# A change to a kernel

A Trainium2 kernel in raw Bass. Each change is traced through the code before it is run; then its result is given, and at the end why.

## The inputs

From the reference program:

~~~python
D_MODEL = 1024
BATCH = 1
SEQ = 512
DEPTH = 2
CHUNK = 64
HEAD_DIM = 64
ROPE_THETA = 10000.0
EPS = 1e-6
NEG = -1e30
SWA_WINDOW = 128
SWA_CHUNKS = SWA_WINDOW // CHUNK
SWA_Q_HEADS = 8
SWA_KV_HEADS = 2
SWA_GROUP = SWA_Q_HEADS // SWA_KV_HEADS
SWA_WIDTH = SWA_Q_HEADS * HEAD_DIM
SWA_KV_WIDTH = SWA_KV_HEADS * HEAD_DIM
SSM_WIDTH = 256
SSM_GROUP_CH = 16
SSM_GROUPS = SSM_WIDTH // SSM_GROUP_CH
SSM_STATE = 64
SSM_DT_MIN = 1e-3
SSM_DT_MAX = 1e-1
FOX_HEADS = 4
FOX_WIDTH = FOX_HEADS * HEAD_DIM
FOX_BLOCK = 128
MIX_WIDTH = SWA_WIDTH + SSM_WIDTH + FOX_WIDTH
D_FF = 2816
IN_SIZES = (SWA_WIDTH, SWA_KV_WIDTH, SWA_KV_WIDTH, SSM_WIDTH, FOX_WIDTH, FOX_WIDTH, FOX_WIDTH, FOX_HEADS)
IN_WIDTH = sum(IN_SIZES)
IN_SPLITS = tuple(int(s) for s in np.cumsum(IN_SIZES)[:-1])
MIX_SPLITS = (SWA_WIDTH, SWA_WIDTH + SSM_WIDTH)
kernel_name = "hymba_swa_s5_fox_macaron_trunk"
~~~

The reference program's inputs, by name, type and shape:

~~~text
x: float32 [1, 512, 1024]
norm_gains: float32 [2, 6, 1024]
ffn1_gate: float32 [2, 1024, 2816]
ffn1_up: float32 [2, 1024, 2816]
ffn1_down: float32 [2, 2816, 1024]
w_in: float32 [2, 1024, 1796]
swa_sinks: float32 [2, 8]
ssm_lambda_re: float32 [2, 16, 64]
ssm_lambda_im: float32 [2, 16, 64]
ssm_log_dt: float32 [2, 16]
ssm_b_re: float32 [2, 16, 64, 16]
ssm_b_im: float32 [2, 16, 64, 16]
ssm_c_re: float32 [2, 16, 16, 64]
ssm_c_im: float32 [2, 16, 16, 64]
ssm_d: float32 [2, 256]
ssm_glu_w: float32 [2, 256, 256]
ssm_glu_b: float32 [2, 256]
fox_f_bias: float32 [2, 4]
mix_norm_gain: float32 [2, 1024]
w_out: float32 [2, 1024, 1024]
ffn2_gate: float32 [2, 1024, 2816]
ffn2_up: float32 [2, 1024, 2816]
ffn2_down: float32 [2, 2816, 1024]
~~~

## The kernel

This version passes the check below. Parts that the changes do not touch are left out, as marked.

~~~python
from contextlib import ExitStack
import numpy as np
import concourse.bass as bass
from concourse import mybir
F32 = mybir.dt.float32
F32R = mybir.dt.float32r
BF16 = mybir.dt.bfloat16
I32 = mybir.dt.int32
ALU = mybir.AluOpType
ACT = mybir.ActivationFunctionType
AX = mybir.AxisListType
P = 128
SEQ = 512
# ... lines 14 to 19 left out
KH = KF // 2
TOK = SEQ // P
HD = 64
SWA_HEADS, FOX_HEADS = 8, 4
SWA_PAIRS, FOX_PAIRS = SWA_HEADS // 2, FOX_HEADS // 2
# ... lines 25 to 29 left out
SCALE = HD ** -0.5
# ... lines 31 to 63 left out
STAGE_GAIN = (0, 2, 4)
# ... lines 65 to 78 left out
N_SWA = SWA_PAIRS * GROUPS_OF_CHUNKS
ITEMS = [("swa", j, None, g, None) for j in range(SWA_PAIRS) for g in range(GROUPS_OF_CHUNKS)]
ITEMS += [("fox", j, 2 * j + a, i, list(range(i + 1))) for j in range(FOX_HEADS // 2) for i in range(TOK) for a in range(2)]
N_ITEMS = len(ITEMS)
N_PAIRS = SWA_PAIRS + FOX_PAIRS
def units_of(m):
    return (m, 1) if m < TILE["fc"] else (m, 2) if m == TILE["fc"] else (m + 1, 1)
def bank_of(m):
    if m in IN_BANK0:
        return 0, IN_BANK0.index(m)
    if m in IN_BANK1:
        return 1, IN_BANK1.index(m)
    return {2: 2, 3: 3, 4: 5, 5: 6, TILE["kc0"]: 7, TILE["qc1"]: 6}[m], None
# ... lines 92 to 105 left out
def ahead(s, i):
    pi = s % 3
    half = pi == 1 and i in (2, 3)
    slot = in_slot(i) if pi == 1 else gu_slot(i, s)
    since = ((6, 3, 4, 5, 6, 7, 7) if pi == 1 else (5, 4, 6, 5, 5, 7) if pi else (2, 4, 4, 5, 6, 6) if s else (2, 4, 3, 4, 4, 3))[i]
    return (s // 3) * U_LAYER + STAGE_UNIT[pi] + i, slot, KD // 2 * (half and i == 3), KD // 2 if half and i == 2 else KD, since
def n_first(s):
    return 5 if s % 3 == 1 else 4
def last_item(pr):
    return (pr + 1) * GROUPS_OF_CHUNKS if pr < SWA_PAIRS else N_SWA + (pr - SWA_PAIRS + 1) * 2 * TOK
# ... lines 116 to 140 left out
def build(nc, x, norm_gains, ffn1_gate, ffn1_up, ffn1_down, w_in, swa_sinks, lam_re, lam_im, log_dt,
# ... lines 142 to 148 left out
    with ExitStack() as ctx:
        def sb(name, shape, dt=F32):
            return ctx.enter_context(nc.sbuf_tensor(name, shape, dt))
        def sem(name):
            return ctx.enter_context(nc.semaphore(name))
        hT = sb("hT", [P, KD, SEQ])
        with ExitStack() as alias:
            hrow = alias.enter_context(nc.sbuf_tensor("hrow", [P, KD, SEQ], F32))
# ... lines 157 to 166 left out
        sig = sb("sig", [P, 2, SEQ])
        full = sb("full", [P, 2, SEQ])
        sq = sb("sq", [P, 2, SEQ])
# ... lines 170 to 179 left out
        sinks = sb("sinks", [P, DEPTH, SWA_PAIRS])
        nsinks = sb("nsinks", [P, DEPTH, SWA_PAIRS])
# ... lines 182 to 188 left out
        rrow = sb("rrow", [P, TOK])
# ... lines 190 to 193 left out
        with ExitStack() as alias:
            alias.enter_context(nc.sbuf_tensor("par_head", [P, 8, SEQ], F32))
            par = alias.enter_context(nc.sbuf_tensor("par", [P, 2, SEQ], F32))
            maskf = alias.enter_context(nc.sbuf_tensor("maskf", [P, K_COS - K_CAUSAL], F32))
            alias.enter_context(nc.sbuf_tensor("par_rest", [P, 12 * SEQ - (K_COS - K_CAUSAL)], F32))
            xrow = alias.enter_context(nc.sbuf_tensor("xrow", [P, KD, SEQ], F32))
        with ExitStack() as setup:
            def at(name, shape):
                return setup.enter_context(nc.sbuf_tensor(name, shape, F32))
# ... lines 203 to 223 left out
        qa = sb("qa", [P, SWA_PAIRS, SEQ])
# ... lines 225 to 237 left out
        va = sb("va", [P, TOK, P])
        vc = sb("vc", [P, FOX_PAIRS, TOK, P])
        vT = sb("vT", [P, SEQ])
        cosr = sb("cosr", [P, 2, SEQ])
# ... lines 242 to 257 left out
        gelu_tiles = [(sig[:, 0, :], sig[:, 1, :]), (rot[:, 0, :], rot[:, 1, :])]
        branch_r = [hst[:, 0, :], hst[:, 1, :], gst[:, 0, :]]
        ps = [ctx.enter_context(nc.psum_tensor(f"ps{b}", [P, SEQ], F32)) for b in range(8)]
# ... lines 261 to 284 left out
        yv = sem("gained_output_ready")
# ... lines 286 to 311 left out
        dve_c = sem("vector_step")
# ... lines 313 to 348 left out
        swp = sem("swapped_halves_ready")
        qk_rdy = sem("rotated_tile_ready")
# ... lines 351 to 381 left out
        s_hcopy = sem("residual_rows_copied")
        s_row = sem("output_rows_transposed")
        s_rowc = sem("output_rows_ready")
        s_out = sem("output_stored")
# ... lines 386 to 395 left out
        def _(sp):
            x_rows = xrow[:, :, :].rearrange("p (t a) n -> p t a n", t=TOK)
            def x_quarter(i):
                sp.dma_start(x_rows[:, :, i // 2, i % 2 * 2 * P:(i % 2 + 1) * 2 * P],
                             x[0].rearrange("(t p) d -> p t d", p=P)[:, :, i * 2 * P:(i + 1) * 2 * P]).then_inc(s_in2[i], 16)
            sp.dma_start(ident[:, :], const[:, K_ID:K_ID + P]).then_inc(s_in, 16)
            x_quarter(0)
            def late_params():
                sp.dma_start(par[R_LRE:R_LRE + 16, 1, 0:P],
                             lam_re.rearrange("l (t g) s -> (l t) (g s)", g=2)).then_inc(s_par, 16)
                sp.dma_start(par[R_LIM:R_LIM + 16, 1, 0:P],
                             lam_im.rearrange("l (t g) s -> (l t) (g s)", g=2)).then_inc(s_par, 16)
                sp.dma_start(par[R_LDT:R_LDT + 16, 1, P:P + 2],
                             log_dt.rearrange("l (t g) -> (l t) g", g=2)).then_inc(s_par, 16)
                sp.dma_start(par[R_B:R_B + 16, 1, 0:P], mix_gain.rearrange("l (k p) -> (l k) p", p=P)).then_inc(s_par, 16)
                sp.dma_start(par[R_B + 16:R_C, 1, 0:P], glu_b.rearrange("l (k p) -> (l k) p", p=P)).then_inc(s_par, 16)
                sp.dma_start(maskf[:, :], const[:, K_CAUSAL:K_COS]).then_inc(s_par, 16)
            def load(n, slot, dst, src):
                sp.wait_ge(w_split, n + 1)
                sp.sem_inc(sp_gate, 1)
                sp.dma_start(dst, src).then_inc(landed[slot], 16)
            def columns(w, l, c0):
                return w[bass.ds(l, 1), :, c0].rearrange("a (k p) f -> p (a k) f", p=P)
            def ffn_loads(l, base_gu, base_down, gate, up, down):
# ... lines 420 to 424 left out
                            x_quarter(1)
                    x_quarter(2)
                    x_quarter(3)
                    late_params()
                with sp.Fori(1 if first else 0, KF // 2) as j:
                    for i in range(4):
                        load(l * U_LAYER + j * 4 + base_gu + i, i, raw[:, i, 0:KD, :],
                             columns((gate, up)[i % 2], l, bass.ds(j * (2 * P) + (i // 2) * P, P)))
                with sp.Fori(0, KD // 2) as j:
                    for i in range(4):
                        rows = slice((i % 2) * KH * P, (i % 2 + 1) * KH * P)
                        load(l * U_LAYER + j * 4 + base_down + i, i, raw[:, i, :, :],
                             down[bass.ds(l, 1), rows, bass.ds(j * (2 * P) + (i // 2) * P, P)]
                             .rearrange("a (k p) f -> p (a k) f", p=P))
            def mixer_params(l):
                sp.wait_ge(y_used, l * (3 * KD) + KD + 2)
                sp.dma_start(view2(cosr[:, :, :]), const[:, K_COS:K_ALL]).then_inc(m_load, 16)
                sp.dma_start(gluw[:, :, :], glu_w[bass.ds(l, 1)].rearrange("a (k p) n -> p (a k) n", p=P)).then_inc(m_load, 16)
            for l in range(DEPTH):
                ffn_loads(l, U_GU1, U_DOWN1, ffn1_gate, ffn1_up, ffn1_down)
                for m, (_, c0) in enumerate(COLS):
                    u0, nu = units_of(m)
                    nk = KD // nu
                    if u0 == 7:
                        mixer_params(l)
                    for h in range(nu):
                        u = u0 + h
                        load(l * U_LAYER + U_IN + u, u % 4, raw[:, u % 4, 0:nk, :],
                             w_in[bass.ds(l, 1), h * nk * P:(h + 1) * nk * P, c0:c0 + P]
                             .rearrange("a (k p) f -> p (a k) f", p=P))
                with sp.Fori(0, N_OUT // 4) as j:
                    for i in range(4):
                        load(l * U_LAYER + j * 4 + U_OUT + i, i, raw[:, i, 0:KD, :],
                             columns(w_out, l, bass.ds(j * (4 * P) + i * P, P)))
                ffn_loads(l, U_GU2, U_DOWN2, ffn2_gate, ffn2_up, ffn2_down)
            for t in range(TOK):
                sp.wait_ge(s_rowc, 2 * t + 2)
                sp.dma_start(out[0, t * P:(t + 1) * P, :],
                             hrow[:, 2 * t:2 * t + 2, :].rearrange("p a n -> p (a n)")).then_inc(s_out, 16)
            sp.wait_ge(s_out, 16 * TOK)
        @block.tensor
        def _(pe):
            pe.sem_inc(unit_done, SPLIT_SLOTS)
            pe.wait_ge(dve_c, 1)
            for _ in range(SPIN_START):
                pe.matmul(ps[0][:, 0:P], ones[:, :], ones[:, :], start=True, stop=True, skip_group_check=True)
            def turn_x(k):
                if k % 2 == 0:
                    pe.wait_ge(s_in2[k // 2], 16)
                if k >= 4:
                    pe.wait_ge(h_new, k - 3)
                for t in range(TOK):
                    mm = pe.transpose(ps[4 + k % 4][:, t * P:(t + 1) * P],
                                      xrow[:, 2 * t + k // 4, (k % 4) * P:(k % 4 + 1) * P], ident[:, :])
                mm.then_inc(s_xt, 1)
            def turn_params():
                pe.wait_ge(s_set, 1)
                pe.wait_ge(h_new, 7)
                pe.transpose(ps[PARAM_BANK][:, 0:R_C], par[0:R_C, 1, 0:P], ident[0:R_C, 0:R_C]).then_inc(s_set2, 1)
            pe.wait_ge(s_in, 16 * 2)
            pe.transpose(ps[3][:, 0:96], par[0:96, 0, 0:P], ident[0:96, 0:96]).then_inc(s_set2, 1)
            for _ in range(SPIN_X[0]):
                pe.matmul(ps[2][:, 0:P], ones[:, :], ones[:, :], start=True, stop=True, skip_group_check=True)
            for k in range(2):
                turn_x(k)
            for _ in range(SPIN_X[1]):
                pe.matmul(ps[2][:, 0:P], ones[:, :], ones[:, :], start=True, stop=True, skip_group_check=True)
            def three(bank, slot, kw, kx, first, last):
                pe.matmul(bank, w_tile(True, slot, kw), xh[:, kx, :], start=first, stop=False)
                pe.matmul(bank, w_tile(True, slot, kw), xl[:, kx, :], start=False, stop=False)
                return pe.matmul(bank, w_tile(False, slot, kw), xh[:, kx, :], start=False, stop=last)
            def unit_x(n, slot, bank, k0=0, nk=KD, between=None):
                pe.wait_ge(w_split, n + RAW_SLOTS + 1)
                for k in range(nk):
                    if k == 3 and between is not None:
# ... lines 500 to 502 left out
            def first_four(cols, xn, s):
                seen = set()
                order = FIRST if s else FIRST0
                if s:
                    for cols_h in (FIRST_HALF, SECOND_HALF):
                        first = cols_h is FIRST_HALF
                        for k in range(HALVED):
# ... lines 510 to 513 left out
                            for u in ALL4:
                                if u not in seen:
                                    seen.add(u)
# ... lines 517 to 531 left out
                for step, (ks, us_) in enumerate(order):
# ... lines 533 to 537 left out
                    for u in us_:
                        if u not in seen:
                            seen.add(u)
# ... lines 541 to 566 left out
            def post_sum_first(s):
                pe.wait_ge(sq_h0, s + 1)
                pe.matmul(ps[POST_BANK][:, FIRST_HALF], ones[:, :], sq[:, 1, FIRST_HALF], start=False, stop=True,
                          skip_group_check=True).then_inc(post_h0, 1)
            def post_sum_second(s):
                pe.wait_ge(sq_rdy, s * KD + KD)
                pe.matmul(ps[POST_BANK][:, SECOND_HALF], ones[:, :], sq[:, 1, SECOND_HALF], start=False, stop=True,
# ... lines 574 to 669 left out
                        for k in range(KH):
                            f = (i % 2) * KH + k
                            pe.matmul(bank, wh[:, slot, k, :], Hh[:, f, :], start=(f == 0), stop=False)
                            pe.matmul(bank, wh[:, slot, k, :], Hl[:, f, :], start=False, stop=False)
                            mm = pe.matmul(bank, wl[:, slot, k, :], Hh[:, f, :], start=False, stop=(f == KF - 1))
                        mm.then_inc(unit_done, 1)
                last = l == DEPTH - 1 and f_ffn == 1
                down_pair(0, True)
                if last:
                    residual_rows((0, 1))
                    down_pair(1, False)
                    residual_rows((2, 3))
                with pe.Fori(2 if last else 1, KD // 2 if last else KD // 2 - 1) as j:
                    down_pair(j, False)
                if last:
                    output_rows(l * (3 * KD) + d_base)
                else:
                    down_pair(KD // 2 - 1, False, True)
            def residual_rows(ts):
                pe.wait_ge(h_new, DEPTH * 3 * KD)
                pe.wait_ge(gu_free, DEPTH * 2 * KF + 2)
                for t in ts:
                    if t >= 2:
                        pe.wait_ge(s_hcopy, 2 * t - 2)
                    for half in range(2):
                        for k in range(4):
                            mm = pe.transpose(ps[2 * (t % 2) + half][:, k * P:(k + 1) * P],
                                              hT[:, 4 * half + k, t * P:(t + 1) * P], ident[:, :])
                        mm.then_inc(s_hrow, 1)
            def output_rows(dn):
                def turn_y(t, half):
                    for k in range(4):
                        mm = pe.transpose(ps[ROW_BANK[t][half]][:, k * P:(k + 1) * P],
                                          yF[:, 4 * half + k, t * P:(t + 1) * P], ident[:, :])
                    mm.then_inc(s_row, 1)
                pe.wait_ge(s_hcopy, 2 * TOK)
                pe.wait_ge(yv, dn + 4)
                for t in range(3):
                    turn_y(t, 0)
                pe.wait_ge(y_used, dn + KD + 1)
                for t in range(TOK):
                    pe.matmul(ps[POST_BANK][:, t:t + 1], acc[:, t * P:(t + 1) * P], ones[:, 0:1],
                              start=(t == 0), stop=False, skip_group_check=True)
                pe.wait_ge(sq_rdy, dn + KD)
                for t in range(TOK):
                    mm = pe.matmul(ps[POST_BANK][:, t:t + 1], sq[:, 1, t * P:(t + 1) * P], ones[:, 0:1],
                                   start=False, stop=True, skip_group_check=True)
                mm.then_inc(post_sum, 1)
                pe.wait_ge(y_used, dn + KD + 2)
                for t in range(3):
                    turn_y(t, 1)
                turn_y(3, 0)
                pe.wait_ge(post_r, 3 * DEPTH)
                turn_y(3, 1)
            def mixer(l):
                base = l * U_LAYER + U_IN
                def bank_free(m):
                    b, place = bank_of(m)
                    if place is not None:
                        pe.wait_ge(proj_free[b], l * len((IN_BANK0, IN_BANK1)[b]) + place + 1)
                def project(m, between=None):
                    b, place = bank_of(m)
                    bank_free(m)
                    u0, nu = units_of(m)
                    for h in range(nu):
                        unit_x(base + u0 + h, in_slot(u0 + h), ps[b][:, :], h * (KD // nu), KD // nu, between)
                def project_part(m, q0, q1):
                    b, place = bank_of(m)
                    u = units_of(m)[0]
                    if q0 == 0:
                        bank_free(m)
                        if m == TILE["kc0"]:
                            pe.wait_ge(y0_rdy, l * 2 + 2)
                        if m == TILE["qc1"]:
                            pe.wait_ge(v_rdy, l * 3 + 2)
                        pe.wait_ge(w_split, base + u + RAW_SLOTS + 1)
                    for k in range(q0 * (KD // 4), q1 * (KD // 4)):
                        mm = three(ps[b][:, :], in_slot(u), k, k, k == 0, k == KD - 1)
                    if q1 == 4:
                        mm.then_inc(unit_done, 1)
                def values(v):
                    pe.wait_ge(vt_rdy, l * 3 + v + 1)
                    for t in range(TOK):
                        mm = pe.transpose(ps[VT_BANK[v]][:, t * P:(t + 1) * P], vT[:, t * P:(t + 1) * P], ident[:, :])
                    mm.then_inc(vt_mm, 1)
                def shifted_values():
                    pe.wait_ge(f_x, l + 1)
                    for t in range(TOK - 1):
                        mm = pe.transpose(ps[VS_BANK][:, t * P:(t + 1) * P], vT[:, CHUNK + t * P:CHUNK + (t + 1) * P], ident[:, :])
                    mm.then_inc(vs_mm, 1)
                def ssm_in():
                    pe.wait_ge(mat_ld, (l + 1) * 16)
                    pe.wait_ge(u_ld, (l + 1) * (16 * CL))
                    pe.wait_ge(qk_rdy, l * (1 + SWA_PAIRS) + 2)
# ... lines 764 to 791 left out
                def scores(n):
# ... lines 793 to 797 left out
                    if kind == "swa":
                        if n == 0:
                            pe.wait_ge(vs_rdy, l + 1)
                        if i == 0:
                            pe.wait_ge(qk_rdy, l * (1 + SWA_PAIRS) + 2 + j)
# ... lines 803 to 830 left out
                def attend(n):
                    kind, j, h, i, keys = ITEMS[n]
                    pe.wait_ge(pt_rdy, l * N_ITEMS + n + (1 if kind == "swa" else 2))
                    pr = j if kind == "swa" else SWA_PAIRS + j
# ... lines 835 to 840 left out
                    if i == 0 and pr >= 2:
                        pe.wait_ge(o_free, l * N_PAIRS + (pr if pr >= SWA_PAIRS else pr - 1))
# ... lines 843 to 866 left out
                def fox_sum(d):
                    pe.wait_ge(b_sq, l * KD + d + 1)
                    pe.matmul(ps[BRANCH[2][0]][:, :], ones[:, :], sq[:, d % 2, :], start=(d == 6), stop=(d == 7)).then_inc(b_mm, 1)
                def glu():
                    pe.wait_ge(y_ld, (l + 1) * 16)
                    pe.wait_ge(o_free, l * N_PAIRS + SWA_PAIRS - 1)
# ... lines 873 to 963 left out
        def _(act):
            act.dma_start(par[0:96, 0, 0:P], norm_gains.rearrange("l g (k p) -> (l g k) p", p=P)).then_inc(s_in, 16)
            act.wait_ge(dve_c, 2)
# ... lines 967 to 973 left out
            def ssm_functions():
# ... lines 975 to 978 left out
                act.activation(ssm[:, 9, :], ssm[:, 7, :], ACT.Sin, scale=0.5).then_inc(s_act0, 1)
# ... lines 980 to 990 left out
            def root(total, width, r, lns, ln_count, done):
                act.activation(r, total, ACT.Ln, bias=eps_t[:, :], scale=1.0 / width).then_inc(lns, 1)
                act.wait_ge(lns, ln_count)
                act.activation(r, r, ACT.Exp, scale=-0.5).then_inc(done, 1)
            def x_half(s, d, cols_h, ready, count, done):
                l, pi = s // 3, s % 3
                act.wait_ge(ready, count)
                act.activation(xh[:, d, cols_h], hT[:, d, cols_h], ACT.Copy,
                               scale=prm[:, bass.ds(l * 48 + STAGE_GAIN[pi] * KD + d, 1)]).then_inc(done, 1)
            def square_half(s, last_unit, which):
# ... lines 1001 to 1006 left out
                act.activation(sq[:, 1, cols_h], ps[b][:, cols_h], ACT.Square).then_inc(sq_rdy if which else sq_h0, 1)
            def post_norm(s):
                if s + 1 == 3 * DEPTH:
                    act.wait_ge(post_sum, s + 1)
                    root(ps[POST_BANK][:, 0:TOK], D_MODEL, rrow[:, :], ln_rdy, s * 2 + 2, post_r)
# ... lines 1012 to 1021 left out
            def square_in(s, d):
# ... lines 1023 to 1026 left out
                act.activation(sq[:, d % 2, :], hT[:, d, :], ACT.Square).then_inc(psq, 1)
            def pre_norm(s):
# ... lines 1029 to 1031 left out
                for d in range(HALVED, KD if s else 0):
                    act.wait_ge(h_new, s * KD + d + 1)
                    act.activation(xh[:, d, :], hT[:, d, :], ACT.Copy,
                                   scale=prm[:, bass.ds(l * 48 + STAGE_GAIN[pi] * KD + d, 1)]).then_inc(x_hi, 1)
# ... lines 1036 to 1053 left out
            def square_out(dn, last_unit, bank):
                act.wait_ge(unit_done, last_unit + SPLIT_SLOTS + 1)
                act.wait_ge(y_used, dn + 1)
                act.activation(sq[:, bank % 2, :], ps[bank][:, :], ACT.Square).then_inc(sq_rdy, 1)
            def ssm_matrix(l, step):
                act.wait_ge(z_mm, l * STEPS + step + 1)
                bank = ps[SET_BANK[step % 2]]
                if step == 0:
                    for h in range(2):
                        r = slice(64 * h, 64 * h + 64)
                        act.activation(cblk[r, :, :, 1 - h, :].rearrange("p r t c -> p (r t) c"),
                                       ident[r, 0:16].unsqueeze(1).to_broadcast([64, 2 * ST, 16]), ACT.Copy,
                                       scale=0.0).then_inc(act_c, 1)
                        for ri in range(2):
                            src = bank[r, ri * 2 * P:(ri + 1) * 2 * P].rearrange("p (t g c) -> p t g c", g=2, c=16)
                            act.activation(cblk[r, ri, :, h, :], src[:, :, h, :], ACT.Copy,
                                           scale=-1.0 if ri else 1.0).then_inc(act_c, 1)
                    for ri in range(2):
                        for h in range(2):
                            r = slice(64 * h, 64 * h + 64)
                            src = bank[r, ri * 2 * P:(ri + 1) * 2 * P].rearrange("p (t g c) -> p t g c", g=2, c=16)
                            last = act.activation(cT[r, ri, :, :], src[:, :, h, :], ACT.Copy, scale=-1.0 if ri else 1.0)
# ... lines 1076 to 1086 left out
            def residual_rows(t):
                for half in range(2):
                    act.wait_ge(s_hrow, 2 * t + half + 1)
                    act.activation(hrow[:, 2 * t + half, :], ps[2 * (t % 2) + half][:, :], ACT.Copy).then_inc(s_hcopy, 1)
            def ffn(l, base_gu, base_down, f_ffn, d_base):
                def silu(fn):
                    act.wait_ge(si_v, fn * 2 + 1)
                    act.activation(sig[:, 1, :], sig[:, 0, :], ACT.Silu).then_inc(si_a, 1)
# ... lines 1095 to 1125 left out
                        four(j, steps(j), 0, l + 1 if j == SET_J - 1 else None)
                with act.Fori(3 if f_ffn else SET_J, KF // 2) as j:
                    four(j, {})
                fn = tiles + KF - 1
                def down_pair(j, peeled, rows=()):
                    for i in range(4):
                        n = j * 4 + (l * U_LAYER + base_down + i)
                        split(n, j + (l * U_LAYER + base_down) // 4, i, down_slot(i), KH)
                        if i == 1:
                            for t in rows:
                                residual_rows(t)
                        if peeled and i == 0:
                            silu(fn)
                            function_set(EXP_LN_SET)
                            high(fn, 1, bass.ds(KF - 1, 1))
                        if i % 2 == 1 and not (peeled and i == 1):
                            square_out(j * 2 + (l * (3 * KD) + d_base + i // 2 - 1), n - 2, DOWN[1 - i // 2])
                last = l == DEPTH - 1 and f_ffn == 1
                down_pair(0, True)
                if last:
                    down_pair(1, False, (0, 1))
                    down_pair(2, False, (2, 3))
                with act.Fori(3 if last else 1, KD // 2) as j:
                    down_pair(j, False)
                s = l * 3 + 2 * f_ffn
                if s + 1 < 3 * DEPTH:
                    for i in range(n_first(s + 1)):
                        split_ahead(s + 1, i)
                    square_half(s, l * U_LAYER + base_down + N_DOWN - 1, 0)
                else:
                    square_out(l * (3 * KD) + d_base + KD - 1, l * U_LAYER + base_down + N_DOWN - 1, DOWN[1])
            def mixer(l):
# ... lines 1158 to 1168 stand in the diff
                    dst = va[:, :, :] if v == 0 else vc[:, v - 1, :, :]
                    act.activation(view2(dst), ps[VT_BANK[v]][:, :], ACT.Copy).then_inc(v_rdy, 1)
                    if v == 0:
                        act.wait_ge(vs_mm, l + 1)
                        act.activation(kz[:, 2, 0:(TOK - 1) * P], ps[VS_BANK][:, 0:(TOK - 1) * P], ACT.Copy).then_inc(vs_rdy, 1)
                def forget():
                    r = slice(CUM0, P)
                    act.wait_ge(f_x, l + 1)
                    act.activation(full[r, 0, :], full[r, 1, :], ACT.Abs, bias=fbias[r, bass.ds(l, 1)]).then_inc(f_e, 1)
                    act.wait_ge(f_e, l * 2 + 1)
                    act.activation(full[r, 0, :], full[r, 0, :], ACT.Exp, scale=-1.0).then_inc(f_e, 1)
                    act.wait_ge(f_e, l * 2 + 2)
                    act.activation(full[r, 0, :], full[r, 0, :], ACT.Ln, bias=ones[r, 0:1]).then_inc(f_ln, 1)
                rotated = 0
                for u in range(5, N_AHEAD + 3):
                    if u > 6:
                        split_unit(base + u, in_slot(u))
                    m = u - 3
                    if m > TILE["fc"] and COLS[m][0][:2] in ("ka", "qa"):
                        swap(m, rotated)
                        rotated += 1
                    if m == TILE["fc"] + 2:
                        forget()
                    if m == TILE["va"] + 3:
                        values(0)
                def exps(n):
                    kind, j, h, i, keys = ITEMS[n]
                    act.wait_ge(s_max, l * N_ITEMS + n + 1)
                    b = n % PROBS
                    if kind == "swa":
                        for cc, _ in chunks_of(i):
                            act.activation(prob[:, b, cc * P:(cc + 1) * P], ps[S_BANK[n % 2]][:, cc * P:(cc + 1) * P], ACT.Exp,
# ... lines 1201 to 1214 left out
                def pair_out(pr):
                    act.wait_ge(pv_mm, l * N_ITEMS + last_item(pr))
                    dst = qa[:, pr, :] if pr < SWA_PAIRS else qf[:, 2 * (pr - SWA_PAIRS), :]
                    act.activation(dst, ps[PV_OF[pr]][:, :], ACT.Copy).then_inc(o_free, 1)
                def square(d):
# ... lines 1220 to 1230 left out
                    act.activation(sq[:, d % 2, :], src, ACT.Square).then_inc(b_sq, 1)
                def sigmoid_of(z, c, done):
                    act.activation(z, z, ACT.Exp, scale=-c).then_inc(gl_a, 1)
# ... lines 1234 to 1236 left out
                    act.activation(z, z, ACT.Exp, scale=-1.0).then_inc(gl_a, 1)
                def gate_step(m, step):
                    z, done = gst[:, m, :], l * 12 + 6
                    if step == 0:
                        act.wait_ge(gl_lg, l * 2 + m + 1)
                        act.activation(z, z, ACT.Exp, scale=-1.0).then_inc(gl_a, 1)
# ... lines 1243 to 1245 left out
                    else:
                        act.wait_ge(gl_a, done + (2, 5)[m])
                        act.activation(z, z, ACT.Exp, scale=-1.0).then_inc(gl_a, 1)
# ... lines 1249 to 1310 left out
            def x_start(k):
                act.wait_ge(s_xt, k + 1)
                act.activation(xh[:, k, :], ps[4 + k % 4][:, :], ACT.Copy, scale=prm[:, k:k + 1]).then_inc(x_hi, 1)
# ... lines 1314 to 1339 left out
        def _(dve):
            V = nc.vector
            steps = [0]
            def link(ins):
                steps[0] += 1
                ins.then_inc(dve_c, 1)
                dve.wait_ge(dve_c, steps[0])
# ... lines 1347 to 1351 left out
            V.memset(ones[:, :], 1.0).then_inc(dve_c, 1)
            V.memset(eps_t[:, :], EPS).then_inc(dve_c, 1)
# ... lines 1354 to 1376 left out
            def ssm_angles():
# ... lines 1378 to 1386 left out
                for c in (C1, C2, C3):
                    link(V.scalar_tensor_tensor(s(TH), s(T1), -c, s(TH), ALU.mult, ALU.add))
# ... lines 1389 to 1391 left out
            def ssm_inverse():
                tt(T1, LR, LR, ALU.mult)
                tt(T2, LI, LI, ALU.mult)
                tt(DEN, T1, T2, ALU.add)
# ... lines 1396 to 1418 left out
            def pre_sum(s, d0=0, d1=KD):
                for d in range(d0, d1):
                    dve.wait_ge(psq, s * KD + d + 1)
                    if d == 1:
                        V.tensor_tensor(acc[:, :], sq[:, 0, :], sq[:, 1, :], ALU.add).then_inc(sq_sum, 1)
                    elif d:
                        dve.wait_ge(sq_sum, s * (KD - 1) + d - 1)
                        V.tensor_tensor(acc[:, :], acc[:, :], sq[:, d % 2, :], ALU.add).then_inc(sq_sum, 1)
            def out_last(l, dn, y, d, half, bank, which):
                dve.wait_ge(sq_rdy, dn + 1)
                V.tensor_scalar(y, ps[bank][:, :], prm[:, bass.ds(l * 48 + which * KD + d, 1)], half,
                                ALU.mult, ALU.mult).then_inc(yv, 1)
                dve.wait_ge(yv, dn + 1)
                dve.sem_inc(y_used, 1)
            def out_tile(l, dn, y, d, half, bank, which, first):
                dve.wait_ge(sq_rdy, dn + 1)
                V.tensor_scalar(y, ps[bank][:, :], prm[:, bass.ds(l * 48 + which * KD + d, 1)], half,
                                ALU.mult, ALU.mult).then_inc(yv, 1)
                if first:
                    V.tensor_copy(acc[:, :], sq[:, bank % 2, :]).then_inc(y_used, 1)
                else:
                    dve.wait_ge(y_used, dn + 2)
                    V.tensor_tensor(acc[:, :], acc[:, :], sq[:, bank % 2, :], ALU.add).then_inc(y_used, 1)
            def out_half(s, y, half, gain, which):
# ... lines 1443 to 1447 left out
                V.tensor_scalar(y(KD - 1, cols_h), ps[b][:, cols_h], prm[:, bass.ds(s // 3 * 48 + gain * KD + KD - 1, 1)], half,
                                ALU.mult, ALU.mult).then_inc(yv if which else yv_h0, 1)
            def post_norm(s, y, half, gain):
                def norm_half0(d):
                    V.tensor_tensor(y(d, FIRST_HALF), y(d, FIRST_HALF), rstd[:, FIRST_HALF], ALU.mult).then_inc(yn_h0, 1)
                    dve.wait_ge(yn_h0, s * HALVED + d + 1)
                    V.tensor_tensor(hT[:, d, FIRST_HALF], hT[:, d, FIRST_HALF], y(d, FIRST_HALF), ALU.add).then_inc(h_new0, 1)
                def norm(d):
# ... lines 1456 to 1458 left out
                    V.tensor_tensor(hT[:, d, cols_h], hT[:, d, cols_h], y(d, cols_h), ALU.add).then_inc(h_new, 1)
# ... lines 1460 to 1465 left out
                dve.wait_ge(yv, s * KD + KD - 1)
# ... lines 1467 to 1472 left out
                out_half(s, y, half, gain, 1)
                dve.wait_ge(yv, s * KD + KD)
# ... lines 1475 to 1483 left out
            def ffn(l, base_gu, base_down, f_ffn, d_base, post_gain):
                def silu(fn, b, between, late=None):
                    V.tensor_tensor(sig[:, 0, :], ps[2 * b][:, :], rstd[:, :], ALU.mult).then_inc(si_v, 1)
                    between()
                    dve.wait_ge(si_a, fn + 1)
                    V.tensor_tensor(sig[:, 1, :], sig[:, 1, :], rstd[:, :], ALU.mult).then_inc(si_v, 1)
                    if late is not None:
                        late()
                def times_up(fn, fb, b, n_up):
                    dve.wait_ge(unit_done, n_up + SPLIT_SLOTS + 1)
                    dve.wait_ge(si_v, fn * 2 + 2)
                    V.tensor_tensor(full[:, fb, :], ps[2 * b + 1][:, :], sig[:, 1, :], ALU.mult).then_inc(h_full, 1)
# ... lines 1496 to 1523 left out
                def powers_step(k):
# ... lines 1525 to 1534 left out
                    step = (lambda: V.tensor_tensor(a, c_i, p_i, ALU.mult), lambda: V.tensor_tensor(b, c_i, p_r, ALU.mult),
                            lambda: V.tensor_tensor(o_r, c_r, p_r, ALU.mult), lambda: V.tensor_tensor(o_i, c_r, p_i, ALU.mult),
                            lambda: V.tensor_tensor(o_r, o_r, a, ALU.subtract if k < 6 else ALU.add),
                            lambda: V.tensor_tensor(o_i, o_i, b, ALU.add) if k < 6 else V.tensor_tensor(o_i, b, o_i, ALU.subtract))
# ... lines 1539 to 1569 left out
                        n = j * 4 + (l * U_LAYER + base_down + i)
                        low(n, i, down_slot(i), KH)
                        if peeled and i == 0:
                            dve.wait_ge(unit_done, l * U_LAYER + base_gu + N_GU - 2 + SPLIT_SLOTS + 1)
                            silu(fn, gu_pair(KF - 1), lambda: low_h(fn - 1, 0, bass.ds(KF - 2, 1)))
                            times_up(fn, 1, gu_pair(KF - 1), l * U_LAYER + base_gu + N_GU - 1)
                            low_h(fn, 1, bass.ds(KF - 1, 1))
                        if i % 2 == 1 and not (peeled and i == 1):
                            d = j * 2 + (i // 2 - 1)
                            out_tile(l, d + (l * (3 * KD) + d_base),
                                     yF[:, bass.ds(d, 1), :].rearrange("p a n -> p (a n)"), d, 0.5,
                                     DOWN[1 - i // 2], post_gain, peeled)
                down_pair(0, True)
                with dve.Fori(1, KD // 2) as j:
                    down_pair(j, False)
                s = l * 3 + 2 * f_ffn
                if s + 1 < 3 * DEPTH:
                    for i in range(n_first(s + 1)):
                        low_ahead(s + 1, i)
                    out_half(s, lambda d, c: yF[:, d, c], 0.5, post_gain, 0)
                else:
                    out_last(l, l * (3 * KD) + d_base + KD - 1, yF[:, KD - 1, :], KD - 1, 0.5, DOWN[1], post_gain)
            def mixer(l):
                base = l * U_LAYER + U_IN
                mlink = link
                def complete(m):
                    u0, nu = units_of(m)
                    dve.wait_ge(unit_done, base + u0 + nu - 1 + SPLIT_SLOTS + 1)
                def free(m, done=None, count=0):
                    if bank_of(m)[1] is not None:
                        if done is not None:
                            dve.wait_ge(done, count)
                        dve.sem_inc(proj_free[bank_of(m)[0]], 1)
                def rotate(m, r, scale, outs):
                    dve.wait_ge(swp, l * (1 + SWA_PAIRS) + r + 1)
# ... lines 1605 to 1616 stand in the diff
                                    ps[bank_of(m)[0]][:, :].rearrange("p (c j) -> p c j", j=CL),
                                    rstd[:, :].rearrange("p (c j) -> p c j", j=CL), ALU.mult).then_inc(us_rdy, 1)
                    free(m, us_rdy, l * 2 + m + 1)
                def value_columns(m, v):
                    complete(m)
                    if v:
                        dve.wait_ge(vt_mm, l * 3 + v)
                        dve.wait_ge(vs_mm, l + 1)
                    V.tensor_tensor(vT[:, :], ps[bank_of(m)[0]][:, :], rstd[:, :], ALU.mult).then_inc(vt_rdy, 1)
                    free(m, vt_rdy, l * 3 + v + 1)
                def fox_tile(m, order):
                    complete(m)
                    name = COLS[m][0]
                    dst, scale = (qf, SCALE) if name[0] == "q" else (kf, 1.0)
                    if name == "kc0":
                        dve.wait_ge(o_mm, l + 1)
                        dve.wait_ge(sy_mm, l + 1)
                    for a in range(2):
                        rows = slice(HD * a, HD * a + HD)
                        V.scalar_tensor_tensor(dst[0:HD, 2 * int(name[2]) + a, :], ps[bank_of(m)[0]][rows, :], scale,
                                               rstd[rows, :], ALU.mult, ALU.mult).then_inc(fox_rdy if a else dve_c, 1)
                    steps[0] += 1
                    free(m, fox_rdy, l * 4 + order + 1)
                def forget(m):
                    r = slice(CUM0, P)
                    complete(m)
                    mlink(V.tensor_tensor(full[r, 1, :], ps[bank_of(m)[0]][r, :], rstd[r, :], ALU.mult))
                    free(m)
                    dve.sem_inc(f_x, 1)
                def forget_sum():
                    r = slice(CUM0, P)
                    dve.wait_ge(f_ln, l + 1)
                    mlink(V.tensor_scalar(full[r, 1, :], full[r, 1, :], fbias[r, bass.ds(l, 1)], 0.0,
                                          ALU.add, ALU.min))
                    mlink(V.tensor_tensor(full[r, 1, :], full[r, 1, :], full[r, 0, :], ALU.subtract))
                    mlink(V.tensor_tensor_scan(full[r, 0, :], ones[r, 0:1].to_broadcast([32, SEQ]), full[r, 1, :], 0.0,
                                               ALU.mult, ALU.add))
                    mlink(V.tensor_scalar(full[r, 1, :], full[r, 0, :], -1.0, None, ALU.mult))
                    dve.sem_inc(cum_rdy, 1)
                def ssm_turn():
# ... lines 1657 to 1662 left out
                    V.tensor_tensor(rot[:, 0, :], rot[:, 0, :], rot[:, 1, :], ALU.add).then_inc(rot_rdy, 1)
                    V.tensor_tensor(rot[:, 2, :], rot[:, 2, :], rot[:, 3, :], ALU.subtract).then_inc(rot_rdy, 1)
                def ssm_scan():
                    dve.wait_ge(rot_rdy, l * 6 + 6)
                    for ri in range(2):
                        V.tensor_tensor_scan(gst[:, ri, :], dec[:, :, :].rearrange("p t c -> p (t c)"),
                                             rot[:, 2 * ri, :], 0.0, ALU.mult, ALU.add).then_inc(sc_rdy, 1)
                def maxes(n):
# ... lines 1671 to 1673 left out
                    if kind == "swa":
                        mlink(V.tensor_reduce(stat[:, b, 0:4], ps[S_BANK[n % 2]][:, :].rearrange("p (c k) -> p c k", k=P),
# ... lines 1676 to 1681 left out
                def norms(n):
# ... lines 1683 to 1685 left out
                    if kind == "swa":
                        mlink(V.tensor_tensor(stat[:, b, 4:8], stat[:, b, 4:8], stat[:, b, 8:12], ALU.add))
                        mlink(V.reciprocal(stat[:, b, 4:8], stat[:, b, 4:8]))
# ... lines 1689 to 1691 left out
                    else:
                        nk = len(keys) * P
                        mlink(V.reciprocal(stat[:, b, 2:3], stat[:, b, 2:3]))
# ... lines 1695 to 1715 left out
                for i in range(2):
                    mlink(V.tensor_tensor(cosr[:, i, :], cosr[:, i, :], rstd[:, :], ALU.mult))
# ... lines 1718 to 1742 left out
                for s_ in range(N_ITEMS + LAG_N):
# ... lines 1744 to 1756 left out
                    if s_ in GELU_AT:
# ... lines 1758 to 1760 left out
                        mlink(V.tensor_tensor(a2, y, y, ALU.mult))
                        mlink(V.tensor_scalar(a2, a2, 0.044715, 1.0, ALU.mult, ALU.add))
                        mlink(V.tensor_tensor(z, a2, y, ALU.mult))
# ... lines 1764 to 1769 left out
                    if s_ == GLU_AT + 1:
                        dve.wait_ge(gl_mm, l * 2 + 2)
                        for m in range(2):
                            V.tensor_scalar(gst[:, m, :], ps[GLU_BANK[m]][:, :],
                                            prm[:, bass.ds(R_GLUB + l * 2 + m, 1)], -40.0,
                                            ALU.add, ALU.max).then_inc(gl_lg, 1)
# ... lines 1776 to 1781 left out
                    if s_ in ADD_AT:
                        d = ADD_AT[s_]
                        dve.wait_ge(b_sq, l * KD + d + 1)
                        if d in (1, 5):
                            if d == 5:
                                dve.wait_ge(b_mm, l * 4 + 1)
                            V.tensor_tensor(acc[:, :], sq[:, 0, :], sq[:, 1, :], ALU.add).then_inc(b_add, 1)
                        else:
                            dve.wait_ge(b_add, l * 4 + d - 1)
                            V.tensor_tensor(acc[:, :], acc[:, :], sq[:, d % 2, :], ALU.add).then_inc(b_add, 1)
# ... lines 1792 to 1822 left out
            x_rest(2)
            x_rest(3)
            x_keep(1)
            low_ahead(0, 2)
            x_keep(2)
            low_ahead(0, 3)
            x_keep(3)
            x_rest(4)
            x_keep(4)
            pre_sum(0, 0, 2)
            x_rest(5)
            x_keep(5)
            spread()
            pre_sum(0, 2, 3)
            x_rest(6)
            x_keep(6)
            pre_sum(0, 3, 4)
            x_rest(7)
            x_keep(7)
            pre_sum(0, 4, KD)
            low_ahead(0, 4)
            ssm_columns()
            ssm_angles()
            low_ahead(0, 5)
            for l in range(DEPTH):
                ffn(l, U_GU1, U_DOWN1, 0, 0, 1)
                post_norm(l * 3, lambda d, c: yF[:, d, c], 0.5, 1)
                mixer(l)
                post_norm(l * 3 + 1, lambda d, c: yM[:, d, c], 1.0, 3)
                ffn(l, U_GU2, U_DOWN2, 1, 2 * KD, 5)
                if l < DEPTH - 1:
                    post_norm(l * 3 + 2, lambda d, c: yF[:, d, c], 0.5, 5)
            dve.wait_ge(post_r, 3 * DEPTH)
            for t in range(TOK):
                for half in range(2):
                    dve.wait_ge(s_row, half * 3 + t + 1 if t < 3 else 7 + half)
                    V.scalar_tensor_tensor(hrow[:, 2 * t + half, :], ps[ROW_BANK[t][half]][:, :], rrow[:, t:t + 1],
                                           hrow[:, 2 * t + half, :], ALU.mult, ALU.add).then_inc(s_rowc, 1)
        @block.gpsimd
        def _(pool):
            G = nc.gpsimd
            def await_(semaphore, value):
                pool.wait_ge(semaphore, value)
                pool.sem_inc(pool_gate, 1)
            (LR, LI, LDT, DT, MAG, TH, KK, RR, SN, SH, CS, ABR, ABI, T1, T2, DEN, ZR, ZI) = range(18)
            pool.memset(fbias[:, :], 0.0).then_inc(pool_c, 1)
            pool.wait_ge(pool_c, 1)
            await_(s_in2[3], 16)
            pool.dma_start(fbias[P - FOX_HEADS:P, :], fox_f_bias.rearrange("l h -> h l"),
                           allow_slow_non_contiguous=True).then_inc(s_small, 16)
            pool.dma_start(sinkr[:, :, :].rearrange("p l h -> p (l h)"),
                           swa_sinks.rearrange("l h -> (l h)").unsqueeze(0).to_broadcast([P, DEPTH * SWA_HEADS]))\
                .then_inc(s_small, 16)
            n = [1]
            def settle(ins):
                n[0] += 1
                ins.then_inc(pool_c, 1)
                await_(pool_c, n[0])
            def times(o, x, y, a, b):
                (o_r, o_i), (x_r, x_i), (y_r, y_i) = o, x, y
                G.tensor_tensor(a, x_i, y_i, ALU.mult)
                G.tensor_tensor(b, x_i, y_r, ALU.mult)
                G.tensor_tensor(o_r, x_r, y_r, ALU.mult)
                settle(G.tensor_tensor(o_i, x_r, y_i, ALU.mult))
                G.tensor_tensor(o_r, o_r, a, ALU.subtract)
                settle(G.tensor_tensor(o_i, o_i, b, ALU.add))
            def square_wk():
                G.tensor_tensor(wk[:, 2:4, :], wk[:, 0:2, :], wk[:, 0:2, :], ALU.mult)
                settle(G.tensor_tensor(wk[:, 4, :], wk[:, 0, :], wk[:, 1, :], ALU.mult))
                G.tensor_tensor(wk[:, 0, :], wk[:, 2, :], wk[:, 3, :], ALU.subtract)
                settle(G.tensor_tensor(wk[:, 1, :], wk[:, 4, :], wk[:, 4, :], ALU.add))
# ... lines 1894 to 1899 left out
            def ssm_products():
# ... lines 1901 to 1907 left out
                settle(G.tensor_scalar(s(CS), s(T1), -2.0, 1.0, ALU.mult, ALU.add))
                tt(ABR, MAG, CS, ALU.mult)
                tt(ABI, MAG, SN, ALU.mult)
                settle(G.tensor_scalar(s(ABR), s(ABR), -1.0, None, ALU.add))
                tt(T1, ABR, LR, ALU.mult)
                tt(T2, ABI, LI, ALU.mult)
                tt(T1, T1, T2, ALU.add)
# ... lines 1915 to 1919 left out
            def ssm_setup(l):
# ... lines 1921 to 1980 left out
                settle(G.tensor_tensor(resp[r, :, :], resp[r, :, :], dtmp[r, :, :], ALU.add))
# ... lines 1982 to 1994 left out
            for l in range(DEPTH):
# ... lines 1996 to 2017 left out
                settle(G.tensor_tensor(hst[:, 1, :], hst[:, 1, :], im_c, ALU.add))
# ... lines 2019 to 2078 left out
~~~

## The check

Each version is built for the chip and then run in the instruction-level simulator with its race detector on. The run must end, and the outputs must be finite and agree with the reference within bounds. A version can fail by a data race, a semaphore race, a deadlock, NaN or inf, wrong values, a read of memory that it has not written, or a refusal by the build. The simulator fills memory that was never written with NaN and refuses most reads of bytes that still belong to an earlier tile. The race detector takes semaphore waits and drains, with what follows from them, as order. Queue order serves between TensorE's matmuls and transposes, except in the row-tile case below; on another engine it does not order a compute instruction's write after an earlier compute instruction's read, whatever the distance. It also counts as data races, when nothing orders them, two engines on one PSUM bank and 32-partition quadrant, reads included; two matmuls from different row tiles of one tiling mode into one bank and quadrant; and two Pool instructions in which different Q7 cores both read or both write the same 16 partitions, the cores being counted from each operand's start partition. A wait on an engine's compute instruction covers its earlier compute instructions. Most reads of SBUF or PSUM bytes last written under another tensor's name are refused, padding included.

## Change 1, to the kernel above

~~~diff
--- before.py
+++ after.py
@@ -1158,11 +1158,11 @@
                 base = l * U_LAYER + U_IN
                 def swap(m, r):
                     act.wait_ge(unit_done, base + units_of(m)[0] + SPLIT_SLOTS + 1)
-                    if r:
-                        act.wait_ge(qk_rdy, l * (1 + SWA_PAIRS) + r)
+                    if r > 1:
+                        act.wait_ge(qk_rdy, l * (1 + SWA_PAIRS) + r - 1)
                     for q in range(4):
                         o = 32 * (q ^ 1)
-                        act.activation(sig[o:o + 32, 1, :], ps[bank_of(m)[0]][32 * q:32 * q + 32, :],
+                        act.activation((sig, sq)[r % 2][o:o + 32, 1, :], ps[bank_of(m)[0]][32 * q:32 * q + 32, :],
                                        ACT.Copy).then_inc(swp if q == 3 else act_c, 1)
                 def values(v):
                     act.wait_ge(vt_mm, l * 3 + v + 1)
@@ -1605,12 +1605,13 @@
                     mlink(V.scalar_tensor_tensor(sig[:, 0, :], ps[bank_of(m)[0]][:, :], scale, cosr[:, 0, :],
                                                  ALU.mult, ALU.mult))
                     free(m)
-                    mlink(V.scalar_tensor_tensor(sig[:, 1, :], sig[:, 1, :], scale, cosr[:, 1, :], ALU.mult, ALU.mult))
+                    other = (sig, sq)[r % 2]
+                    mlink(V.scalar_tensor_tensor(other[:, 1, :], other[:, 1, :], scale, cosr[:, 1, :], ALU.mult, ALU.mult))
                     for dst, rows in outs[:-1]:
-                        V.tensor_tensor(dst, sig[rows, 0, :], sig[rows, 1, :], ALU.add).then_inc(dve_c, 1)
+                        V.tensor_tensor(dst, sig[rows, 0, :], other[rows, 1, :], ALU.add).then_inc(dve_c, 1)
                         steps[0] += 1
                     dst, rows = outs[-1]
-                    V.tensor_tensor(dst, sig[rows, 0, :], sig[rows, 1, :], ALU.add).then_inc(qk_rdy, 1)
+                    V.tensor_tensor(dst, sig[rows, 0, :], other[rows, 1, :], ALU.add).then_inc(qk_rdy, 1)
                 def ssm_input(m):
                     complete(m)
                     V.tensor_tensor(us[:, m, :].rearrange("p (j c) -> p c j", j=CL),
~~~

### Trace

1. The diff, hunk by hunk. In ACT `swap`, the wait `if r: qk_rdy >= l*5 + r` becomes `if r > 1: qk_rdy >= l*5 + r - 1`, and the destination becomes `sig[:,1,:]` for even r and `sq[:,1,:]` for odd r. In DVE `rotate`, the in-place product with `cosr[:,1,:]` and the final adds read `other = (sig, sq)[r % 2]`. PSUM banks, increments and shapes are unchanged.

2. The counts come first. Each layer has `1 + SWA_PAIRS` = 5 rotations, r = 0..4, and each ends in one `qk_rdy` increment on `outs[-1]`. After rotation k of layer l, `qk_rdy` is 5l+k+1. The buffers are r=0 sig, 1 sq, 2 sig, 3 sq, 4 sig. Both engines use the same parity, since `rotated` on ACT and r in `rotate` both number the rotations from 0 in each layer; the `swp` wait at 5l+r+1 ties them together.

3. Does ACT overwrite a half that DVE is still reading? At r=2 ACT waits for 5l+1, so rotation 0, the last reader of `sig[:,1]`, is done. At r=3 it waits for 5l+2, so rotation 1, the last reader of `sq[:,1]`, is done. At r=4 it waits for 5l+3, so rotation 2 is done. The increment sits on the last add, and a wait on an engine's compute instruction covers its earlier compute instructions, so the `outs[:-1]` adds are covered. Same-buffer reuse is closed.

4. Does `swp` still identify one rotation now that ACT may run one ahead? The wait `swp >= 5l+r+1` can be met only after ACT's (r+1)th swap in the layer, because ACT alone increments `swp`, in its program order. If swap 1 finishes early, `swp` is 5l+2 while DVE waits for 5l+1, which is already met by swap 0. The increment is on q=3, and the wait covers q=0..2 as earlier ACT instructions. No different engine can satisfy it.

5. The `act_c` increments of q=0..2 stay at three per swap and come from ACT alone. Counts used elsewhere are unaffected. `dve_c` is unchanged too: `mlink` twice plus one `steps` per entry of `outs[:-1]`.

6. Who last touched `sq[:,1,:]` before swap r=1, which waits on no `qk_rdy`? The stage-1 input squares are written by ACT into `sq[:, d%2, :]`, d=7 being the last in slot 1. Write after write there is on one engine with a reader between. That reader is DVE `pre_sum`, `acc += sq[:,1]` with `.then_inc(sq_sum, 1)`. The total over `acc` is then a TensorE product, and ACT's root reads that total. `pre_norm` comes on ACT ahead of the mixer swaps, and the root cannot start before the total, so ACT has observed the d=7 read. The body that holds the root's wait (lines 1036 to 1053) is left out; the dependence itself is one of data.

7. TensorE also reads `sq[:,1,:]` in `post_sum_first` and `post_sum_second`, for stage 0. Their sum feeds `post_norm`, which feeds `hT`, and ACT waits for `h_new` before `xh` and before squaring for stage 1. Both reads precede the swap by that chain. The Square that ACT itself wrote for slot 1 is older still.

8. Who uses `sq[:,1,:]` after swap r=3? The next writer is ACT `square(d)` with odd d, in the item phase. The last rotation reader is rotation 3, at `qk_rdy` 5l+4, and the final ACT wait in the swaps is now only 5l+3. Is rotation 3 ordered before the square? In the items ACT waits `s_max >= l*N_ITEMS + n + 1`, incremented by DVE `maxes(n)`. For the swa items of pair j, PE `scores` waits for `qk_rdy >= 5l+2+j`; j=3 needs 5l+5, all five rotations. The branch squares take finished outputs of the branches, and `pair_out` waits for `pv_mm`. Even the early items follow the projection loop on DVE's stream, and a wait on a DVE `maxes` covers its earlier instructions. The write follows rotation 3.

9. `sig[:,1,:]` afterwards is a gelu tile, written by the gelu steps in the item loop, after all rotations on DVE. ACT activations on it wait on counts from there. The swap r=4 write is followed by rotation 4 through `swp`, so nothing overlaps.

10. PSUM: could the earlier swap meet a DVE read of its bank? ACT reads `ps[bank_of(m)]` after `unit_done`; DVE reads it in `rotate` only after `swp`. If tile m shares its bank with the previous rotated tile, TensorE wrote m only after `proj_free`, which `free` increments behind the linked DVE read, so unit_done for m implies the earlier read is over. If the banks differ, there is no collision, since the Trainium skill's page on PSUM puts the conflict at the same bank and quadrant. TensorE's refill of m's own bank follows DVE's `free`, hence also ACT's swap.

11. The lost wait also ordered other ACT work by accident. `values(0)` writes `va` after `vt_mm` and `kz[:,2]` after `vs_mm`, its own waits. `forget` reads `full` after `f_x`. Splits have their own unit counts. `exps` waits on `s_max`. None of these printed writes touches a region that a rotation reads: rotations read `sig`, `sq`, `cosr` and the bank.

12. Deadlock: the new waits are each one lower than before or absent, and DVE's waits are the same, so every wait edge is weaker and no cycle can arise.

13. Legality and bytes. `sq` is `[P, 2, SEQ]` F32 as `sig` is, so no space is added. The four copies with o = 32, 0, 96, 64 fill all 128 partitions under the name `sq` before DVE reads. The two SBUF inputs `sig[rows,0,:]` and `other[rows,1,:]` share a start partition, so no mixed-quadrant hazard of the Trainium skill's VectorE page arises; `other` and `cosr` both start at 0. Values are the same as before.

14. Weighing: no fault follows from the printed lines. The riskiest new access is ACT's write of `sq[:,1,:]` at r=1, closed by the chain `sq_sum`, total, root before the mixer swaps; the later one, `square(d)` against rotation 3, is closed by `s_max`. A residue of doubt is a use of `sq` in an unprinted line during projection. The forecast is that the version passes.

Verdict before the run: it passes the check (chance of passing: 88 in 100).

### Result

The version failed with a data race.

~~~text
RaceCondition: Single-core race (core 0)
WRITE(sig) without proper synchronization with prior op READ(sig) which is DVE instruction #280, but this WRITE is only synchronized with DVE instructions through #278.
Prior Instruction I-11081 : DVE TensorTensor out=[dt.float32@kz_set+131072:[[2048, 64], [1, 512]]] in=[dt.float32@sig_set:[[1024, 64], [1, 512]], dt.float32@sig_set+512:[[1024, 64], [1, 512]]] op=AluOpType.add  update:S[vector_step]++1
Current Instruction I-11089 : DVE TensorScalarPtr wait:S[swapped_halves_ready]>=2 out=[dt.float32@sig_set:[[1024, 128], [1, 512]]] in=[dt.float32@ps6_set:[[512, 128], [1, 512]], 0.125, dt.float32@cosr_set:[[1024, 128], [1, 512]]] op0=AluOpType.mult reverse0=False op1=AluOpType.mult reverse1=False apply_transpose=False is_tensor_scalar_addr=False is_scalar_tensor_tensor=True is_tensor_tensor_scan=False negate_second_output=False  update:S[vector_step]++1
~~~

## Trying a fix

The message sets a DVE write of `sig[:, 0, :]`, waiting for `swp >= 2`, against an earlier `rotate` add that reads both halves of `sig`. The count 2 means layer 0, r = 1. DVE is known finished only through #278, while the add is #280. Before the change, swap r waited for `qk_rdy >= 5l + r`, so its `swp` also told DVE that rotation r-1 had ended. `if r > 1` with `r - 1` removes that: swap 1 waits for no rotation, and later swaps vouch only for rotation r-2. `sig[:, 0, :]` is still single, and queue order on DVE does not order a write after a read. The repair must order each first product after the previous rotation's adds. A DVE wait in `rotate` does so for every r and keeps ACT one swap ahead.

~~~diff
--- before.py
+++ after.py
@@ -1602,4 +1602,5 @@
                         dve.sem_inc(proj_free[bank_of(m)[0]], 1)
                 def rotate(m, r, scale, outs):
+                    dve.wait_ge(qk_rdy, l * (1 + SWA_PAIRS) + r)
                     dve.wait_ge(swp, l * (1 + SWA_PAIRS) + r + 1)
                     mlink(V.scalar_tensor_tensor(sig[:, 0, :], ps[bank_of(m)[0]][:, :], scale, cosr[:, 0, :],
~~~

After rotation r-1 `qk_rdy` is 5l + r, raised by its last add, so the wait covers all its reads of `sig[:, 0, :]`. At r = 0 it names the previous layer's final count, 0 in layer 0. Every awaited increment stands earlier in DVE's own stream, so no deadlock arises. The remaining risk is a second race on `sq[:, 1, :]`, or an order in left-out lines that rested on the old ACT wait; that seems smaller than the evidence for closure. Chance of passing: 87 in 100.

The patched version passed the check.

The run confirms that a DVE wait on the previous rotation's last add removes the race, and that no second fault shows in the check; the patched version was not run on a chip. The patch cures the fault and keeps ACT's early swap. At r = 0 the wait names the previous layer's count; the kernel before change 1 passed with no `qk_rdy` wait there, so the check does not need it at r = 0.

## Why change 1 failed

The deciding rule is the check's: off TensorE, queue order does not order a compute instruction's write after an earlier compute instruction's read. Before the change, ACT's wait in `swap` carried that order to DVE through `swp`. The Trainium skill measures stale data on VectorE for a read after a write and calls that engine's queue strict FIFO; for this write after a read, harm on a chip is unclear.

The trace in hindsight. Step 11 went wrong. It took up only that the lost wait "also ordered other ACT work by accident" and did not ask what the wait ordered for DVE, which receives it through `swp`. It lists `sig` among what rotations read, yet looks only at ACT's writes. Step 3's "Same-buffer reuse is closed" holds for ACT's copies into half 1 of `sig` and `sq`; half 0, written by DVE in each rotation, was not visited. Step 9's "so nothing overlaps" likewise speaks only of half 1. Step 10 says that the refill of m's own bank "follows DVE's `free`". This fails for at least one rotated tile: the message puts r = 1 on `ps6`, and `bank_of` gives that tile no place, so `free` does nothing. The next refill of `ps6`, in `ssm_in`, waits for `qk_rdy >= l * (1 + SWA_PAIRS) + 2` instead. This slip played no part in the failure. Step 12 noted that the wait edges became weaker but used this only against deadlock. Step 14's "no fault follows from the printed lines" is false, and it put the greatest risk on `sq`.

The printed `swap` and `rotate` were enough to suspect it: `rotate` opens with the `swp` wait alone, and its final adds are not linked. What DVE does between two rotations is in left-out lines; the message shows that nothing there closed the order between r = 0 and r = 1. The counts in steps 2 to 4 stand.

To carry over. When a handshake wait is loosened to double-buffer one operand, list every buffer the old wait ordered through the other engine's semaphore, including scratch that the waiting engine itself rewrites and that stays single.
